# A change to a kernel

A Trainium2 kernel in raw Bass. Each change is traced through the code before it is run; then its result is given, and at the end why.

## The inputs

From the reference program:

~~~python
D_MODEL = 2048
BATCH = 1
SEQ = 512
DEPTH = 1
D_MIX = D_MODEL
WIDTH_A = D_MIX // 2
WIDTH_B = D_MIX - WIDTH_A
CHUNK = 128
HEADS_A = 8
DH_A = WIDTH_A // HEADS_A
HEADS_B = 16
DH_B = WIDTH_B // HEADS_B
Q_BLOCK = 128
EPS = 1e-6
SPLIT_SIZES = (WIDTH_A, WIDTH_A, WIDTH_A, WIDTH_B, WIDTH_B, WIDTH_B, WIDTH_B, HEADS_B)
D_IN = sum(SPLIT_SIZES)
DEPTH_2 = 2
GRID_W = 64
CTX_LEN = 256
GLA_HEADS = 4
GLA_DK = 256
GLA_DV = 256
GLA_KEY_W = GLA_HEADS * GLA_DK
GLA_VAL_W = GLA_HEADS * GLA_DV
GLA_GATE_RANK = 16
GLA_TAU = 16.0
GLA_CHUNK = 64
CONV_W = D_MODEL // 2
CONV_K = 3
POOL_W = D_MODEL
POOL_WINDOWS = (2, 4, 8, 16)
POOL_GROUP = POOL_W // len(POOL_WINDOWS)
E_SIZES = (GLA_KEY_W, GLA_VAL_W, GLA_GATE_RANK, GLA_GATE_RANK, GLA_KEY_W, GLA_VAL_W,
           CONV_W, CONV_W, CONV_W, CONV_W)
E_IN = sum(E_SIZES)
E_STATE_COLS = GLA_KEY_W + GLA_VAL_W + 2 * GLA_GATE_RANK
E_MIX = GLA_VAL_W + CONV_W
O_IN = 2 * POOL_W
LN_EPS = 1e-5
_drawn_inputs = setup_inputs
def setup_inputs(seed=0):
    out = dict(first_inputs(seed))
    for name, value in second_inputs(seed + 1).items():
        if name != "x":
            out[name + "_2"] = value
    return out
def setup_inputs(seed=0):
    import zlib
    import numpy as np
    out = dict(_drawn_inputs(seed))
    spreads = {}
    factors = {'b_ada': 4.917,
     'ln_v_b': 8.0,
     'ctx_2': 8.0,
     'c_ctx_2': 8.0,
     'b_ada_2': 6.424,
     'w_gate_f_2': 8.0,
     'b_gate_f_2': 8.0,
     'w_gate_b_2': 8.0,
     'b_gate_b_2': 8.0,
     'gla_norm_w_2': 47.913,
     'pool_scale_2': 46.305}
    for name, (base, spread) in spreads.items():
        noise = np.random.default_rng([zlib.crc32(name.encode()), seed]).standard_normal(out[name].shape)
        drawn = base * np.exp(spread * noise) if base else spread * noise
        out[name] = jnp.asarray(drawn.astype(out[name].dtype))
    for name, factor in factors.items():
        out[name] = (out[name] * factor).astype(out[name].dtype)
    return out
~~~

## The kernel

This version passes the check below. Parts that the changes do not touch are left out, as marked.

~~~python
import numpy as np
import concourse.bass as bass
from concourse import mybir
P = 128
D = 2048
S = 512
SC = 256
KT = D // P
GC = 512
NT = S // P
NTC = SC // P
EPS, LN_EPS = 1e-6, 1e-5
# ... lines 13 to 22 left out
def plan():
    g = []
    def add(name, w, col, n, mode, operand, kt=KT, tile0=0, tok=S, width=GC):
        for i in range(n):
            g.append(dict(name=name, i=i, n=n, w=w, col=col + GC * i, width=width, mode=mode,
# ... lines 28 to 42 left out
    add("ek", E_IN, GC, 1, "T", 3)
# ... lines 44 to 52 left out
    for i in range(4):
        g.append(dict(name="pool", i=i, n=4, w=f"w_pool_2.{i}", col=0, width=GC, mode="T", operand=6,
# ... lines 55 to 58 left out
    for n, x in enumerate(g):
# ... lines 60 to 74 left out
VEC = {}
_at = 0
for _n, _k in (("c", 16), ("c2", 16), ("cc", 16), ("norm_g", 16), ("final_g", 16), ("b_ada", 144),
               ("ln_g", 32), ("ln_b", 32), ("gla_w", 2), ("conv", 24), ("pool_s", 16)):
    VEC[_n] = _at
# ... lines 80 to 86 left out
assert KT in [T_HEAD + sum(T_LEVEL[:n + 1]) for n in range(len(LEVELS))]
# ... lines 88 to 92 left out
def first_use(operand):
    return next(n for n, x in enumerate(GROUPS) if x["operand"] == operand)
# ... lines 95 to 128 left out
START_RING, SLABS, SLAB = 6, 4, 4
AT_VA, AT_K, AT_V, AT_WST, AT_BS, AT_F, AT_FQ = 2048, 6144, 10240, 14336, 15360, 16384, 16896
AT_NEGF, AT_LOGIT, AT_PT, AT_OTOK, AT_QST, AT_KST = 2048, 3072, 4096, 5120, 14336, 15360
AT_XRES, AT_SQ, AT_RSTD, AT_SUM, AT_QSUM = 2048, 4096, 8192, 12544, 13568
AT_MR, AT_SHIFT, AT_MEAN, AT_MSQ = 6144, 6656, 7168, 7680
# ... lines 134 to 141 left out
AT_OUT = 8704
ARENA = 17408
class Build:
    def __init__(self, nc, A, out):
# ... lines 146 to 151 left out
        self.Y = sb("Y", [P, KT, S])
        self.w_raw = sb("w_raw", [P, RAW, 2, GC])
        self.w_hi = sb("w_hi", [P, RING, GC], f32r)
        self.w_lo = sb("w_lo", [P, RING, GC], f32r)
        self.a_raw = sb("a_raw", [P, 2, 2, GC])
        self.acc = sb("acc", [P, 2, 2, GC])
        self.const = sb("const", [P, N_CONST])
        self.masks = sb("masks", [P, len(LEVELS), P], u8)
        self.vec = sb("vec", [P, NVEC])
# ... lines 161 to 165 left out
        self.ps = nc.alloc_psum_tensor("ps", [P, 8, GC], f32)
# ... lines 167 to 182 left out
    def at(self, word, *shape):
        n = 1
        for k in shape:
            n *= k
        assert word + n <= ARENA, (word, shape)
        v = self.arena[:, word:word + n]
        if len(shape) == 2:
            v = v.rearrange("p (a b) -> p a b", a=shape[0])
        if len(shape) == 3:
            v = v.rearrange("p (a b c) -> p a b c", a=shape[0], b=shape[1])
        return v
    def sem(self, name):
        if name not in self.sems:
            self.sems[name] = self.nc.alloc_semaphore(name)
        return self.sems[name]
# ... lines 198 to 216 left out
def sync_program(B, sp):
    A, sem, at = B.A, B.sem, B.at
    sp.dma_start(B.const[:, :], A["const"]).then_inc(sem("const_in"), 16)
    sp.dma_start(at(AT_X_TOK, NT, D), A["x"][0].rearrange("(n p) d -> p n d", p=P)).then_inc(sem("x_in"), 16)
    ring = at(AT_START, START_RING, 2, GC)
    w_ada = A["w_ada"][0].rearrange("(k p) (h n) -> p k h n", p=P, h=3)
    for n in range(SLABS * KT):
# ... lines 224 to 226 left out
        sp.dma_start(ring[:, n % START_RING, :, :], w_ada[:, kt, 0:2, slab * GC:(slab + 1) * GC])\
# ... lines 228 to 233 left out
    c = GROUPS[FIRST["f"]]["part"] * GC
    for m in range(KT // 2):
# ... lines 236 to 240 left out
        sp.dma_start(ring[:, n % START_RING, :, :], w_part[:, 2 * m:2 * m + 2, c:c + GC])\
# ... lines 242 to 245 left out
    def weights(n, m, r=0):
# ... lines 247 to 252 left out
        if by_blocks(g):
            block, half = divmod(m, 2)
            sp.dma_start(B.w_raw[:, slot, :, :].rearrange("p a (k c) -> p (a k) c", c=P),
                         B.weight(g)[:, 8 * half:8 * half + 8, g["col"] + block * P:g["col"] + (block + 1) * P])\
# ... lines 257 to 262 left out
    def modulation(n, m):
# ... lines 264 to 268 left out
        c = part % 12 * GC
# ... lines 270 to 273 left out
        sp.dma_start(B.a_raw[:, m % 2, :, :], src[:, 2 * m:2 * m + 2, c:c + GC]).then_inc(B.a_in[m % 2], 16)
    def stream(n, middle=None):
        pairs = GROUPS[n]["kt"] // 2
        before = n and GROUPS[n - 1]["part"] is not None
# ... lines 278 to 310 left out
    def attention_turn(r, k):
# ... lines 312 to 317 left out
        for m in range(KT // 2):
            slot = (g["kc"] // 2 + m) % RAW
            sp.wait_ge(sem("lo_done"), r * 16 + (g["kc"] + 2 * m - 2 * RAW + 2))
            sp.dma_start(B.w_raw[:, slot, :, :],
                         B.weight(g)[:, 2 * m:2 * m + 2, r * GC + g["col"]:r * GC + g["col"] + GC])\
# ... lines 323 to 342 left out
    def head_turn(i):
        g = GROUPS[FIRST["beside"]]
        for m in range(KT):
            slot = (g["kc"] // 2 + m) % RAW
            sp.wait_ge(sem("lo_done"), i * 32 + (g["kc"] + 2 * m - 2 * RAW + 2))
            col = g["col"] + m // 8 * GC
            cols = slice(col, col + GC) if isinstance(i, int) else bass.ds(i * 2 * GC + col, GC)
# ... lines 350 to 383 left out
    for n, name in enumerate(names):
# ... lines 385 to 399 left out
        if name == "f":
            sp.wait_ge(sem("op_tile"), KT)
            sp.wait_ge(sem("va_used"), 4 * SLABS)
            for r, v in enumerate(("ln_v_g", "ln_v_b")):
                sp.dma_start(at(TMP, 2, 1024)[:, r, :], A[v].to_broadcast([P, 1024])).then_inc(sem("ln_rows_in"), 16)
        if name == "q" and g["i"] == 0:
            sp.wait_ge(sem("f_summed"), 1)
            sp.dma_start(B.f_sp, B.arena[96:112, AT_F:AT_F + S]).then_inc(sem("f_spilled"), 16)
            sp.wait_ge(sem("f_spilled"), 16)
            for b in range(NT):
                sp.dma_start(at(AT_FQ, NT, HEADS_B)[:, b, :],
                             B.f_sp[:, b * P:(b + 1) * P].rearrange("h p -> p h")).then_inc(sem("f_cols_in"), 16)
        if name in ("wo1", "wo2", "wo3") and not by_blocks(g):
            residual(n)
        if name == "wo1" and g["i"] == 2:
            sp.dma_start(at(AT_CTOK, NTC, D), A["ctx_2"][0].rearrange("(n p) d -> p n d", p=P)).then_inc(sem("ctx_in"), 16)
        if name == "cr":
            sp.wait_ge(sem("gates_cleared"), 1)
# ... lines 418 to 423 stand in the diff
    sp.wait_ge(sem("out_done"), 64)
def gate_weights(B, sp, dst, cols, signal):
    for d, (w, b) in enumerate((("w_gate_f_2", "b_gate_f_2"), ("w_gate_b_2", "b_gate_b_2"))):
        sp.dma_start(dst[16 * d:16 * d + 16, d, :], B.A[w][0][:, cols]).then_inc(signal, 16)
        sp.dma_start(dst[32:33, d, :], B.A[b][0:1, cols]).then_inc(signal, 16)
N_ROW_LOADS = 12
# ... lines 430 to 435 stand in the diff
        if b >= RAW:
            pool.wait_ge(sem("va_used"), b - RAW + 1)
        pool.dma_start(B.w_raw[:, b % RAW, :, :],
                       B.weight(GROUPS[g])[:, kt:kt + 2, GROUPS[g]["col"]:GROUPS[g]["col"] + GC])\
            .then_inc(B.va_in[b % RAW], 16)
    queries = at(AT_QST, 2, S)
    pool.wait_ge(sem("mixed"), HEADS_A)
    nc.gpsimd.memset(queries[DH_B:P, 0, :], 0.0)
    nc.gpsimd.memset(queries[0:DH_B, 1, :], 0.0)
    for h in range(HEADS_B):
        rows = slice(DH_B * (h % 2), DH_B * (h % 2 + 1))
        if h >= 2:
            pool.wait_ge(sem("scores"), 4 * (h - 1) + 1)
        nc.gpsimd.tensor_copy(queries[rows, h % 2, :], B.Y[rows, 8 + h // 2, :])
        nc.gpsimd.drain().then_inc(sem("queries_in"), 1)
    n = FIRST["wo1"]
    pool.wait_ge(B.bank_free[n % 2], n // 2 + 1)
    nc.gpsimd.memset(at(AT_WGC, 1, 2048)[0:33, 0, :], 0.0)
    nc.gpsimd.drain()
    nc.gpsimd.memset(B.arena[32:33, AT_RC:AT_RC + SC], 1.0)
    nc.gpsimd.drain()
    nc.gpsimd.memset(B.small[0:1, 95:96], 0.0).then_inc(sem("gates_cleared"), 1)
    pool.wait_ge(sem("states_out"), 1)
    nc.gpsimd.memset(at(AT_WG, 1, 512)[0:33, 0, :], 0.0)
    nc.gpsimd.drain()
# ... lines 461 to 466 stand in the diff
    loads = 0
    def vector(name, src):
        nonlocal loads
        k, n = VEC[name], src.shape[0]
        while n:
            r, q = divmod(k, P)
            m = min(n, P - q)
            act.dma_start(rows[q:q + m, r, :], src[0:m, :]).then_inc(sem("rows_in"), 16)
            loads += 1
            k, n = k + m, n - m
            src = src[m:, :] if n else src
    cut = lambda a: a.rearrange("(k p) -> k p", p=P)
    vector("c", cut(A["c"][0]))
# ... lines 480 to 484 left out
    VEC["b_ada_2"] = VEC["b_ada"] + 48
    vector("b_ada_2", A["b_ada_2"].rearrange("l (k p) -> (l k) p", p=P))
    vector("ln_g", A["ln_g_2"].rearrange("l (k p) -> (l k) p", p=P))
    vector("ln_b", A["ln_b_2"].rearrange("l (k p) -> (l k) p", p=P))
# ... lines 489 to 492 left out
def scalar_program(B, act):
    nc, sem, at, ps, Y = B.nc, B.sem, B.at, B.ps, B.Y
    ACT = mybir.ActivationFunctionType
    f32 = mybir.dt.float32
    Act = nc.scalar.activation
    def high_tile(c, width):
# ... lines 499 to 503 left out
        Act(B.w_hi[:, c % RING, 0:width], B.w_raw[:, raw, c % 2, 0:width], ACT.Copy).then_inc(sem("hi_done"), 1)
    def step(n, t):
        c, k, width = GROUPS[n]["kc"], GROUPS[n]["kt"], GROUPS[n]["width"]
        after = GROUPS[n + 1]["width"] if n + 1 < len(GROUPS) else 0
# ... lines 508 to 511 left out
    def ahead(n):
        c, k, width = GROUPS[n]["kc"], GROUPS[n]["kt"], GROUPS[n]["width"]
        after = GROUPS[n + 1]["width"] if n + 1 < len(GROUPS) else 0
        if k == KT and after == width and not early(n) and not split_behind(n, 0) \
                and GROUPS[n]["name"] not in ("wo1", "ck", "cv", "wo2", "wo3"):
            with act.Fori(0, 2) as r:
                for t in range(c + 4, c + 12):
# ... lines 519 to 522 left out
                    Act(B.w_hi[:, t % RING, 0:width], B.w_raw[:, raw, t % 2, 0:width],
                        ACT.Copy).then_inc(sem("hi_done"), 1)
# ... lines 525 to 547 left out
    def high_operand(k):
        Act(B.op_hi[:, k, :], Y[:, k, :], ACT.Copy).then_inc(sem("op_high"), 1)
    def last_tiles(operand):
        n = first_use(operand)
        step(n, 0)
        for j, k in enumerate(LAST_TILES[operand]):
            step(n, 1 + j)
            high_operand(k)
    def conv_ahead(n):
        for t in range(KT):
            high_tile(GROUPS[n]["kc"] + 4 + t, GC)
# ... lines 559 to 564 left out
    def split_hi(operand, src, tok=S, tiles=KT, ready=None):
# ... lines 566 to 568 left out
        for t in range(tiles):
            Act(B.op_hi[:, t, 0:tok], src(t), ACT.Copy).then_inc(sem("op_high"), 1)
            if 4 <= t < 4 + early(first_use(operand)):
                step(first_use(operand), t - 4)
    def context_operand(k):
# ... lines 574 to 580 left out
        Act(x, context_slot(ps, k), ACT.Identity, scale=B.mod[:, 160 + k:161 + k], bias=B.mod[:, 144 + k:145 + k])\
            .then_inc(sem("modulated"), 1)
        nc.scalar.drain()
        Act(B.op_hi[:, k, 0:SC], x, ACT.Copy).then_inc(sem("op_high"), 1)
# ... lines 585 to 601 left out
        Act(r, r, ACT.Exp, scale=-0.5).then_inc(sem("deviation"), 1)
# ... lines 603 to 612 left out
    def context_beside(n, t):
# ... lines 614 to 618 left out
        pair = lambda d, half: at(AT_TC + 2048 * d + 1024 * half, 2, GC)
        if place == ("ck", 0, 3):
            act.wait_ge(sem("variance"), 2)
            Act(at(AT_RSTD, S), at(AT_RSTD, S), ACT.Ln)
        if place == ("ck", 0, 4):
            nc.scalar.drain()
            Act(at(AT_RSTD, S), at(AT_RSTD, S), ACT.Exp, scale=-0.5).then_inc(sem("deviation"), 1)
        for d, at_tile in enumerate((6, 14)):
# ... lines 627 to 633 left out
            if place == (("ck", 0, 8), ("ck", 1, 0))[d]:
                nc.scalar.drain()
                Act(tc[:, d, :], tc[:, d, :], ACT.Ln, bias=1.0).then_inc(sem("ctx_log"), 1)
        for d, at_tile in enumerate((7, 11)):
# ... lines 638 to 642 left out
        if g["name"] == "cv" and not g["i"] and t in (1, 4, 7, 10):
            j = t // 3
            act.wait_ge(sem("normed"), j + 1)
            for k in range(4 * j, 4 * j + 4):
                scale = B.vec[:, VEC["final_g"] + k:VEC["final_g"] + k + 1]
                last = Act(Y[:, k, :], Y[:, k, :], ACT.Copy, scale=scale)
            last.then_inc(sem("scaled"), 1)
        states = at(AT_STO, 8, GC)
        if place == ("cv", 1, 9):
            act.wait_ge(sem("ctx_states"), 1)
            Act(states[:, 0:2, :], ps[:, 0:2, :], ACT.Copy)
            Act(states[:, 2:4, :], ps[:, 6:8, :], ACT.Copy).then_inc(sem("states_out"), 1)
        if place == ("ek", 0, 12):
            act.wait_ge(sem("ctx_states"), 2)
            Act(states[:, 4:8, :], ps[:, 4:8, :], ACT.Copy).then_inc(sem("states_out"), 1)
# ... lines 658 to 671 left out
    def deviation(k):
        act.wait_ge(sem("variance"), k + 3)
        r = at(AT_RSTD, S)
        Act(r, r, ACT.Ln, bias=B.eps[:, 0:1])
        nc.scalar.drain()
        Act(r, r, ACT.Exp, scale=-0.5).then_inc(sem("deviation"), 1)
    def stream_gain(k, t):
        g, b = (VEC[v] + 16 * k + t for v in ("ln_g", "ln_b"))
        return Act(Y[:, t, :], Y[:, t, :], ACT.Identity, scale=B.vec[:, g:g + 1], bias=B.vec[:, b:b + 1])
    def normed_operand():
        n = first_use(5)
        act.wait_ge(sem("w_used"), GROUPS[n]["kc"])
        for t in range(KT):
            act.wait_ge(sem("tile_normed"), t + 1)
# ... lines 686 to 688 left out
            Act(x, Y[:, t, :], ACT.Identity, scale=B.mod[:, 112 + t:113 + t], bias=B.mod[:, 96 + t:97 + t])
            nc.scalar.drain()
            Act(B.op_hi[:, t, :], x, ACT.Copy).then_inc(sem("op_high"), 1)
# ... lines 692 to 702 left out
    Act(B.vec[:, :], ps[:, 0, 0:NVEC], ACT.Copy)
    nc.scalar.drain()
    Act(B.vec[:, 0:48], B.vec[:, 0:48], ACT.Silu).then_inc(sem("vec_ready"), 1)
    for t in range(KT):
        act.wait_ge(sem("turned"), t + 1)
        Act(Y[:, t, :], ps[:, 1 + t % 4, :], ACT.Copy).then_inc(sem("x_turned"), 1)
    norm()
    for slab in range(SLABS):
        for t in range(SLAB):
            k = SLAB * slab + t
            act.wait_ge(sem("modulated"), k + 1)
            Act(B.op_hi[:, k, :], slab_input(B, slab)[:, t, :], ACT.Copy).then_inc(sem("op_high"), 1)
    for c in range(4):
        high_tile(c, GROUPS[FIRST["f"]]["width"])
    for n, g in enumerate(GROUPS):
# ... lines 718 to 727 left out
        if name == "va":
            va = at(AT_VA, NT, 1024)[:, :, i * GC:(i + 1) * GC]
# ... lines 730 to 742 left out
        bank = 4 * (n % 2)
# ... lines 744 to 747 left out
        if name == "f":
# ... lines 749 to 751 left out
            Act(f, ps[96:112, bank, :], ACT.Identity, bias=B.bf[96:112, :]).then_inc(free, 1)
# ... lines 753 to 757 left out
            Act(f2, f2, ACT.Ln, bias=1.0).then_inc(sem("f_log"), 1)
            act.wait_ge(sem("value_variance"), 1)
            Act(B.small[:, 0:4], B.small[:, 0:4], ACT.Sqrt).then_inc(sem("value_deviation"), 1)
        if name == "q":
            if i == 0:
                act.wait_ge(sem("spilled"), 16)
            Act(Y[:, 8 + 4 * i:12 + 4 * i, :], banks, ACT.Copy, scale=DH_B ** -0.5).then_inc(free, 1)
        if name == "k":
            Act(at(AT_K, 8, S)[:, 4 * i:4 * i + 4, :], banks, ACT.Copy).then_inc(free, 1)
        if name == "v":
            Act(at(AT_V, NT, 1024)[:, :, i * GC:(i + 1) * GC], banks, ACT.Copy).then_inc(free, 1)
# ... lines 769 to 781 left out
        if name == "cr":
            Act(B.arena[0:32, AT_RC:AT_RC + SC], ps[0:32, bank, 0:SC], ACT.Copy).then_inc(free, 1)
        if name == "ck":
            Act(at(AT_KC, NTC, 1024)[:, :, i * GC:(i + 1) * GC], ps[:, bank:bank + 2, :], ACT.Copy).then_inc(free, 1)
        if name == "cv":
            Act(at(AT_VC, NTC, 1024)[:, :, i * GC:(i + 1) * GC], ps[:, bank:bank + 2, :], ACT.Copy).then_inc(free, 1)
            if i == 1:
                from_mod(3)
        if name == "r":
            act.wait_ge(sem("gates_cleared"), 2)
            Act(B.arena[0:32, AT_RT:AT_RT + S], ps[0:32, bank, :], ACT.Copy).then_inc(free, 1)
        if name == "ek":
            act.wait_ge(sem("spilled"), 80)
            Act(Y[:, 4 * i:4 * i + 4, :], banks, ACT.Copy).then_inc(free, 1)
        if name == "eq":
            Act(Y[:, 8 + 4 * i:12 + 4 * i, :], banks, ACT.Copy, scale=DK ** -0.5).then_inc(free, 1)
        if name == "ev":
            Act(at(AT_VE, NT, 1024)[:, :, i * GC:(i + 1) * GC], banks, ACT.Copy).then_inc(free, 1)
        if name == "gt":
            Act(at(AT_GATE, KT, S)[:, 4 * i:4 * i + 4, :], banks, ACT.Silu).then_inc(free, 1)
        if name == "egb" and i == 1:
            act.wait_ge(sem("mixer_out"), 2)
            last_tiles(4)
        if name in ("wo2", "wo3") and i == 3:
            last_square(name == "wo3", 3)
            deviation(name == "wo3")
        if name == "wo2" and i == 3:
            normed_operand()
        if name == "pool" and i == 3:
# ... lines 811 to 825 stand in the diff
            out_taken(j - 1)
    out_taken(3)
OUT_BANK = 4 * ((len(GROUPS) - 1) % 2)
CONV_AT = [(0, 9), (0, 12), (0, 15), (1, 1), (1, 4), (1, 7), (1, 10), (1, 13)]
MOD_OPERANDS = {0: 0, 2: 16, 3: 32}
def modulated(operand):
    return MOD_OPERANDS[operand]
UNITS = NT * HEADS_B
def attention_scalar(B, act):
    nc, sem, at, ps, Y = B.nc, B.sem, B.at, B.ps, B.Y
    ACT = mybir.ActivationFunctionType
    Act = nc.scalar.activation
    logit, p_t = at(AT_LOGIT, 2, S), at(AT_PT, 2, S)
# ... lines 839 to 842 left out
    def high_to(tiles):
        nonlocal made
        while made < tiles:
# ... lines 846 to 849 left out
            Act(B.w_hi[:, c % RING, :], B.w_raw[:, c // 2 % RAW, c % 2, :], ACT.Copy).then_inc(sem("hi_done"), 1)
            made += 1
    def pair_out(q):
        act.wait_ge(sem("o_turned"), q + 3)
        Act(Y[:, 8 + q, :], ps[:, 6, :], ACT.Copy).then_inc(sem("o_taken"), 1)
    for u in range(UNITS + 1):
        if u < UNITS:
            w = P * (u % 4 + 1)
            act.wait_ge(sem("logits"), u + 9)
            Act(logit[:, u % 2, 0:w], logit[:, u % 2, 0:w], ACT.Exp, bias=B.small[:, 8 + u % 2:9 + u % 2],
# ... lines 860 to 862 left out
        if u >= 1:
# ... lines 864 to 866 left out
            Act(p_t[:, (u - 1) % 2, 0:w], ps[:, 6, 0:w], ACT.Copy).then_inc(sem("p_taken"), 1)
# ... lines 868 to 882 left out
def gla_scalar(B, act):
    nc, sem, at, ps, Y = B.nc, B.sem, B.at, B.ps, B.Y
    ACT = mybir.ActivationFunctionType
    Act = nc.scalar.activation
    M, tmp, G, E = at(AT_M, 2, 2, S), at(TMP, 4, S), at(AT_G, 2, S), at(AT_E, 2, S)
    am = at(AT_AM, NT, S)
# ... lines 889 to 895 left out
    with act.Fori(0, GLA_HEADS) as i:
        made = 4
        def high_to(tiles):
            nonlocal made
            while made < tiles:
# ... lines 901 to 904 left out
                Act(B.w_hi[:, c % RING, :], B.w_raw[:, c // 2 % RAW, c % 2, :], ACT.Copy).then_inc(sem("hi_done"), 1)
                made += 1
        def leave(k):
# ... lines 908 to 910 left out
            for b in range(4):
                Act(out[:, b, :], ps[:, b, :], ACT.Copy).then_inc(sem("beside_left"), 1)
        act.wait_ge(sem("heads_done"), i + 1)
        act.sem_inc(sem("scalar_passed"), 1)
        Act(at(AT_VH, NT, DK), at(AT_VE, NT, 1024)[:, :, bass.ds(i * DK, DK)], ACT.Copy)
        Act(M[:, 0, :, :], Y[:, bass.ds(i * 2, 2), :], ACT.Copy)
        Act(M[:, 1, :, :], Y[:, bass.ds(i * 2 + 8, 2), :], ACT.Copy).then_inc(sem("head_staged"), 1)
# ... lines 918 to 921 left out
        Act(tmp, tmp, ACT.Exp, scale=-1.0)
        high_to(6)
        nc.scalar.drain()
        for d in range(2):
            Act(tmp[:, 2 * d:2 * d + 2, :], tmp[:, 2 * d:2 * d + 2, :], ACT.Ln, bias=1.0).then_inc(sem("g_log"), 1)
# ... lines 927 to 945 left out
        for j in range(NT):
            if j:
                last = Act(am[:, j, 0:P * j], ps[:, 4 + j, 0:P * j], ACT.Copy)
            if j < NT - 1:
                last = Act(am[:, j, P * (j + 1):S], ps[:, 4 + j, P * (j + 1):S], ACT.Copy)
# ... lines 951 to 959 left out
        Act(at(AT_R, 1, S), at(AT_R, 1, S), ACT.Exp, scale=-0.5).then_inc(sem("o_deviation"), 1)
# ... lines 961 to 963 left out
def tensor_program(B, pe):
    nc, sem, at, ps, Y = B.nc, B.sem, B.at, B.ps, B.Y
# ... lines 966 to 975 left out
    def block_products(g, n, slot, t, low, taken=None):
        block, quarter = divmod(t, 4)
        if taken is not None:
            pe.wait_ge(sem("part_taken"), taken)
        dst = ps[:, 4 * (n % 2) + block, :]
# ... lines 981 to 991 left out
        bank = 4 * (n % 2)
# ... lines 993 to 1065 left out
        bank = 4 * ((n + 1) % 2)
# ... lines 1067 to 1087 left out
    def context_logits(d):
# ... lines 1089 to 1096 left out
        for t in range(NTC):
            for c in range(2):
                last = mm(ps[:, CONTEXT_BANKS[2 * t + c], :], r_c[0:33, t * P:(t + 1) * P],
                          wg[0:33, d, c * GC:(c + 1) * GC], start=True, stop=True)
        last.then_inc(sem("ctx_logits"), 1)
    def context_sums(d):
# ... lines 1103 to 1105 left out
        la = at(AT_LAC + 2048 * d, 4, GC)
# ... lines 1107 to 1134 left out
    def turn_context(t):
# ... lines 1136 to 1140 left out
        for k in (t, t + 1):
            for j in range(NTC):
                last = turn(context_slot(ps, k)[:, j * P:(j + 1) * P], at(AT_CTOK, NTC, D)[:, j, k * P:(k + 1) * P])
# ... lines 1144 to 1176 left out
    x_tok = at(AT_X_TOK, NT, D)
    for t in range(KT):
        if t >= 4:
            pe.wait_ge(sem("x_turned"), t - 3)
        for j in range(NT):
# ... lines 1182 to 1243 left out
    pe.wait_ge(sem("part_taken"), o - 1)
    pe.wait_ge(sem("part_tile"), KT * o)
    reduce_parts((o - 1) % 2, ps[:, 7, :], 1).then_inc(sem("part_summed"), 1)
    gla_tensor(B, pe, tile_products)
    run(F["egb"], 1)
    run(F["wo2"], 1)
    run(F["wo2"] + 2, 1)
    run(F["xp"], 1)
    run(F["xp"] + 2, 1)
    run(F["gt"], 1)
    run(F["gt"] + 2, 1)
    for i in range(4):
        group(F["pool"] + i)
# ... lines 1257 to 1266 stand in the diff
def mixer_tensor(B, pe, reduce_parts):
    nc, sem, at, ps, Y = B.nc, B.sem, B.at, B.ps, B.Y
    mm = nc.tensor.matmul
    for n in (FIRST["v"], FIRST["v"] + 1):
        pe.wait_ge(B.bank_free[n % 2], n // 2 + 1)
    o = ordinal(FIRST["v"] + 2)
    pe.wait_ge(sem("part_taken"), o - 1)
    pe.wait_ge(sem("part_tile"), KT * o)
    reduce_parts((o - 1) % 2, ps[:, 7, :]).then_inc(sem("part_summed"), 1)
    pe.wait_ge(sem("value_normed"), 2)
    for h in range(HEADS_A):
        if h == HEADS_A - 1:
            pe.wait_ge(sem("part_taken"), o)
        for b in range(NT):
            last = mm(ps[:, h, b * P:(b + 1) * P], at(AT_VA, NT, 1024)[:, b, h * P:(h + 1) * P],
# ... lines 1282 to 1288 left out
def attention_tensor(B, pe, tile_products):
    nc, sem, at, ps, Y = B.nc, B.sem, B.at, B.ps, B.Y
    mm = nc.tensor.matmul
    keys, v = at(AT_K, 8, S), at(AT_V, NT, 1024)
    logit, p_t, o_tok = at(AT_LOGIT, 2, S), at(AT_PT, 2, S), at(AT_OTOK, 2, NT, P)
# ... lines 1294 to 1301 left out
    def turn_outputs(q):
        pe.wait_ge(sem("o_scaled"), 8 * q + 10)
        for b in range(NT):
# ... lines 1305 to 1340 left out
def gla_tensor(B, pe, tile_products):
    nc, sem, at, ps = B.nc, B.sem, B.at, B.ps
    mm = nc.tensor.matmul
    M, tmp, G, E = at(AT_M, 2, 2, S), at(TMP, 4, S), at(AT_G, 2, S), at(AT_E, 2, S)
    am, vh, st = at(AT_AM, NT, S), at(AT_VH, NT, DK), at(AT_ST, 4, DK)
# ... lines 1346 to 1350 left out
    with pe.Fori(0, GLA_HEADS) as i:
# ... lines 1352 to 1374 left out
        for b in range(NT):
# ... lines 1376 to 1380 left out
        for n in range(len(LEVELS)):
# ... lines 1382 to 1385 left out
            for b in range(NT):
                block = slice(b * P, (b + 1) * P)
                for a in range(2):
                    last = mm(ps[:, 5 + n % 3, block], keys[:, a, block], queries[:, a, block],
# ... lines 1390 to 1395 left out
        for j in range(NT):
            for b in range(NT):
# ... lines 1398 to 1414 left out
        for a in range(2):
            cols = slice(a * P, (a + 1) * P)
            for j in range(NT):
# ... lines 1418 to 1428 left out
def vector_program(B, dve):
    nc, sem, at, ps, Y = B.nc, B.sem, B.at, B.ps, B.Y
    ALU, AX = mybir.AluOpType, mybir.AxisListType
    f32 = mybir.dt.float32
    V = nc.vector
    def low_tile(c, width):
# ... lines 1435 to 1437 left out
        V.tensor_tensor(B.w_lo[:, c % RING, 0:width], B.w_raw[:, c // 2 % RAW, c % 2, 0:width],
                        B.w_hi[:, c % RING, 0:width].bitcast(f32), ALU.subtract).then_inc(sem("lo_done"), 1)
    def part_tile(n, t):
        part, o = GROUPS[n]["part"], ordinal(n)
        vectors = [(VEC["c"] if part < 12 else VEC["c2"])] + ([VEC["cc"]] if ctx_part(part) else [])
# ... lines 1443 to 1445 left out
        else:
            k = SLABS * KT + t // 2
            dve.wait_ge(B.start_in[k % START_RING], 16 * (k // START_RING + 1))
            x = at(AT_START, START_RING, 2, GC)[:, k % START_RING, t % 2, :]
        if o or t:
            dve.wait_ge(sem("part_tile"), KT * o + t)
        for v, first in enumerate(vectors):
            col = B.vec[:, first + t:first + t + 1]
# ... lines 1454 to 1461 left out
        after = GROUPS[n + 1]["width"] if n + 1 < len(GROUPS) else 0
# ... lines 1463 to 1477 left out
    def ahead(n):
        g = GROUPS[n]
        c, k, width, part = g["kc"], g["kt"], g["width"], g["part"]
        after = GROUPS[n + 1]["width"] if n + 1 < len(GROUPS) else 0
        before = GROUPS[n - 1]["part"] if n else None
        if k == KT and after == width and not begun(n) and part is None and before is None and g["name"] != "egb" \
                and not split_behind(n, 0) and g["name"] not in ("ck", "cv", "wo3"):
            with dve.Fori(0, 2) as r:
                for t in range(8):
# ... lines 1487 to 1489 left out
                    V.tensor_tensor(B.w_lo[:, x % RING, 0:width], B.w_raw[:, x // 2 % RAW, x % 2, 0:width],
                                    B.w_hi[:, x % RING, 0:width].bitcast(f32), ALU.subtract).then_inc(sem("lo_done"), 1)
# ... lines 1492 to 1500 left out
    def conv_tile(j):
# ... lines 1502 to 1505 left out
        tap = [B.vec[:, VEC["conv"] + 8 * k + j:VEC["conv"] + 8 * k + j + 1] for k in range(3)]
# ... lines 1507 to 1511 left out
        V.scalar_tensor_tensor(out=v[:, :, 1:], in0=u[:, :, :-1], scalar=tap[0], in1=v[:, :, 1:],
                               op0=ALU.mult, op1=ALU.add)
        V.drain()
        V.scalar_tensor_tensor(out=v[:, :, :-1], in0=u[:, :, 1:], scalar=tap[2], in1=v[:, :, :-1],
                               op0=ALU.mult, op1=ALU.add)
# ... lines 1517 to 1524 left out
    def put_part(part, sums, col):
        bias = B.vec[:, VEC["b_ada"] + 4 * part:VEC["b_ada"] + 4 * part + 4]
        V.tensor_tensor(B.mod[:, col:col + 4], sums, bias, ALU.add)
# ... lines 1528 to 1530 left out
    def split_lo(t, src, tok=S, signal=True):
        V.tensor_tensor(B.op_lo[:, t, 0:tok], src, B.op_hi[:, t, 0:tok].bitcast(f32), ALU.subtract)\
# ... lines 1533 to 1563 left out
    def last_tiles(operand):
        n = first_use(operand)
        step(n, 0)
        for j, k in enumerate(LAST_TILES[operand]):
# ... lines 1568 to 1590 left out
    def statistics_beside(n, t):
# ... lines 1592 to 1595 left out
        if i == 1 and t == SHIFTED_AT:
            shift, y = at(AT_SHIFT, 1, S), Y[:, 0:4, :]
            dve.wait_ge(sem("shift_summed"), k + 1)
            V.tensor_scalar(shift[:, 0, :], ps[:, 4 * ((n + 1) % 2) + 2, :], -1.0 / GC, None, ALU.mult)
# ... lines 1600 to 1603 left out
        if i and t == SQUARED_AT:
# ... lines 1605 to 1610 left out
            if i == 3 and not k:
                b, gain = (B.vec[:, VEC[v]:VEC[v] + 16] for v in ("ln_b", "ln_g"))
# ... lines 1613 to 1616 left out
                V.tensor_tensor(scale, scale, gain, ALU.mult)
# ... lines 1618 to 1620 left out
        if by_blocks(g) and t in (6, 8, 12):
            block = (6, 8, 12).index(t)
            dve.wait_ge(sem("w_used"), g["kc"] + 4 * block + 4)
            V.drain()
            stream_added(n, block)
    def statistics(k):
        n = FIRST[("wo2", "wo3")[k]] + 3
        bank = 4 * ((n + 1) % 2)
        mean, msq, r = (at(w, S) for w in (AT_MEAN, AT_MSQ, AT_RSTD))
        dve.wait_ge(sem("summed"), k + 1)
        V.tensor_scalar(mean, ps[:, bank, :], 1.0 / D, None, ALU.mult)
        V.drain()
        V.tensor_tensor(msq, mean, mean, ALU.mult)
        V.drain()
        dve.wait_ge(sem("squares_summed"), 8 + k + 1)
        V.scalar_tensor_tensor(out=r, in0=ps[:, bank + 1, :], scalar=1.0 / D, in1=msq,
                               op0=ALU.mult, op1=ALU.subtract).then_inc(sem("variance"), 1)
        dve.wait_ge(sem("deviation"), k + 3)
        V.tensor_tensor(at(AT_MR, S), mean, r, ALU.mult)
        V.drain()
    def norm_tiles(first, count):
        y = Y[:, first:first + count, :]
        V.tensor_tensor(y, y, at(AT_RSTD, 1, S).to_broadcast([P, count, S]), ALU.mult)
# ... lines 1644 to 1649 stand in the diff
        norm_tiles(1, 1)
        for p in range(KT // 2):
            for t in (2 * p, 2 * p + 1):
                dve.wait_ge(sem("op_high"), KT * 5 + t + 1)
                split_lo(t, at(TMP, 4, S)[:, t % 4, :])
                if t % 2 == 0 and p + 1 < KT // 2:
                    norm_tiles(t + 2, 2)
            for t in (2 * p - 4, 2 * p - 3):
                if 0 <= t < early(n):
                    step(n, t)
    def stream_statistics(n, t):
        g = GROUPS[n]
        if not (g["name"] == "wo1" and g["i"] and t == SQUARED_AT or g["name"] == "ck" and not g["i"] and t == 0):
# ... lines 1663 to 1669 left out
    def stream_added(n, only=None):
# ... lines 1671 to 1687 left out
    def context_beside(n, t):
# ... lines 1689 to 1696 left out
        pair = lambda base, d, half: at(base + 2048 * d + 1024 * half, 2, GC)
        if place == ("ck", 0, 3):
            dve.wait_ge(sem("squares_summed"), 8)
            V.tensor_scalar(at(AT_RSTD, S), ps[:, 7, :], 1.0 / D, EPS, ALU.mult, ALU.add).then_inc(sem("variance"), 1)
        for j, chunk_at in enumerate(((0, 7), (0, 11), (1, 6), (1, 12))):
# ... lines 1702 to 1704 left out
        for d, gates_at in enumerate(((0, 9), (1, 2))):
            if place == ("ck",) + gates_at:
                dve.wait_ge(sem("ctx_log"), d + 1)
                for half in range(2):
                    last = V.scalar_tensor_tensor(out=pair(AT_LAC, d, half), in0=context_banks(ps, half), scalar=0.0,
                                                  in1=pair(AT_TC, d, half), op0=ALU.min, op1=ALU.subtract)
# ... lines 1711 to 1718 left out
    def norm_chunk(j):
        y = Y[:, 4 * j:4 * j + 4, :]
        V.tensor_tensor(y, y, at(AT_RSTD, 1, S).to_broadcast([P, 4, S]), ALU.mult).then_inc(sem("normed"), 1)
# ... lines 1722 to 1724 left out
    def accumulate(n):
        slab, kt = divmod(n, KT)
        sums = B.acc[:, slab % 2, :, :].rearrange("p v c -> p (v c)")
        col = B.vec[:, VEC["c"] + kt:VEC["c"] + kt + 1]
# ... lines 1729 to 1736 left out
    def slab_columns(slab):
        dve.wait_ge(sem("start_summed"), slab + 1)
        k = SLAB * slab
        bias = B.vec[:, VEC["b_ada"]:VEC["b_ada"] + 32].rearrange("p (v c) -> p v c", v=2)[:, :, k:k + SLAB]
        mod = B.mod[:, 0:32].rearrange("p (v c) -> p v c", v=2)[:, :, k:k + SLAB]
        V.tensor_tensor(mod, ps[:, 7, 0:2 * SLAB].rearrange("p (v c) -> p v c", v=2), bias, ALU.add)
        V.drain()
        V.scalar_tensor_tensor(out=B.mod[:, 16 + k:16 + k + SLAB], in0=B.mod[:, 16 + k:16 + k + SLAB], scalar=1.0,
                               in1=B.vec[:, VEC["norm_g"] + k:VEC["norm_g"] + k + SLAB], op0=ALU.add, op1=ALU.mult)
# ... lines 1746 to 1773 left out
    for n in range(SLABS * KT):
        slab, kt = divmod(n, KT)
        accumulate(n)
        if slab == 0:
# ... lines 1778 to 1786 left out
            if kt == 12:
                dve.wait_ge(sem("squares_summed"), 4)
                V.tensor_scalar(at(AT_RSTD_X, S), ps[:, 7, :], 1.0 / D, EPS, ALU.mult, ALU.add)\
# ... lines 1790 to 1819 left out
    for n, g in enumerate(GROUPS):
# ... lines 1821 to 1834 left out
        bank = 4 * (n % 2)
# ... lines 1836 to 1840 left out
        va = at(AT_VA, NT, 1024)
        if name == "f":
# ... lines 1843 to 1845 left out
            for b in range(NT):
                for h in range(2):
                    V.bn_stats(stats[:, b, 6 * h:6 * h + 6], va[:, b, h * GC:(h + 1) * GC])
            V.drain()
            for b in range(NT):
# ... lines 1851 to 1854 left out
        if name == "q" and i == 0:
# ... lines 1856 to 1858 left out
            for b in range(NT):
                V.tensor_scalar(va[:, b, :], va[:, b, :], B.small[:, 64 + 2 * b:65 + 2 * b], B.small[:, 4 + b:5 + b],
                                ALU.subtract, ALU.mult)
# ... lines 1862 to 1872 left out
        if name == "f":
            dve.wait_ge(sem("f_log"), 1)
            f = B.arena[96:112, AT_F:AT_F + S]
            V.scalar_tensor_tensor(out=f, in0=f, scalar=0.0, in1=B.arena[96:112, AT_FQ:AT_FQ + S],
                                   op0=ALU.min, op1=ALU.subtract)
# ... lines 1878 to 1881 left out
        if name == "v" and i == 1:
            take_part(g["part"], ps[:, 7, :], ordinal(n + 1))
            dve.wait_ge(sem("bs_in"), 16)
            for h in range(HEADS_A):
                dve.wait_ge(sem("mixing"), h + 1)
                V.tensor_tensor(Y[:, h, :].rearrange("p (b t) -> p b t", t=P),
                                ps[:, h, :].rearrange("p (b t) -> p b t", t=P),
                                at(AT_BS, HEADS_A, P)[:, h:h + 1, :].to_broadcast([P, NT, P]), ALU.add)\
# ... lines 1890 to 1902 left out
        if name in ("wo1", "wo2", "wo3"):
# ... lines 1904 to 1911 left out
            else:
                last.then_inc(free, 1)
            if k and i == 0:
                V.drain()
                s = at(AT_SUM, 2, S)
                V.tensor_tensor(s, Y[:, 0:2, :], Y[:, 2:4, :], ALU.add)
                V.drain()
                add_pair(AT_SUM)
                V.drain().then_inc(sem("shift_added"), 1)
            if k and i in (1, 2):
                V.drain().then_inc(sem("centred"), 1)
                add_tiles(AT_SUM, Y[:, 4 * i:4 * i + 4, :])
            if k and i == 3:
                statistics(k - 1)
# ... lines 1926 to 1935 stand in the diff
            dve.wait_ge(sem("spilled"), 80 + 16 * (i + 1))
            V.drain()
            pool_vector(B, dve, i, banks, free, lambda t: step(n + 1, t))
        if name == "pool":
            if i == 0:
                m = FIRST["gt"] + 3
                for k in (m - 1, m):
                    dve.wait_ge(B.bank_free[k % 2], k // 2 + 1)
            for t in range(4):
                f = 4 * i + t
                last = V.scalar_tensor_tensor(out=Y[:, f, :], in0=ps[:, bank + t, :],
                                              scalar=B.vec[:, VEC["pool_s"] + f:VEC["pool_s"] + f + 1],
                                              in1=at(AT_GATE, KT, S)[:, f, :], op0=ALU.mult, op1=ALU.mult)
            last.then_inc(free, 1)
            if i == 3:
                last_tiles(7)
def attention_vector(B, dve):
    nc, sem, at, ps, Y = B.nc, B.sem, B.at, B.ps, B.Y
    ALU, AX = mybir.AluOpType, mybir.AxisListType
    V = nc.vector
    logit, neg_f, f_col, o_tok = at(AT_LOGIT, 2, S), at(AT_NEGF, 2, S), at(AT_FQ, NT, HEADS_B), at(AT_OTOK, 2, NT, P)
# ... lines 1957 to 1961 left out
    def low_to(tiles):
        nonlocal made
        while made < tiles:
# ... lines 1965 to 1967 left out
            V.tensor_tensor(B.w_lo[:, c % RING, :], B.w_raw[:, c // 2 % RAW, c % 2, :],
                            B.w_hi[:, c % RING, :].bitcast(mybir.dt.float32), ALU.subtract)\
# ... lines 1970 to 1977 left out
    for u in range(UNITS + 2):
        if u < UNITS:
# ... lines 1980 to 1986 left out
            V.scalar_tensor_tensor(out=L, in0=neg_f[:, h % 2, 0:w], scalar=f_col[:, b, h:h + 1],
                                   in1=ps[:, 4 + u % 2, 0:w], op0=ALU.subtract, op1=ALU.add)\
# ... lines 1989 to 2011 left out
def gla_vector(B, dve):
    nc, sem, at, ps, Y = B.nc, B.sem, B.at, B.ps, B.Y
    ALU = mybir.AluOpType
    V = nc.vector
    M, tmp, G, E = at(AT_M, 2, 2, S), at(TMP, 4, S), at(AT_G, 2, S), at(AT_E, 2, S)
    am = at(AT_AM, NT * NT, P)
    am_diag = am[:, 0:NT * NT:NT + 1, :]
# ... lines 2019 to 2024 left out
    with dve.Fori(0, GLA_HEADS) as i:
        made = 4
        def low_to(tiles):
            nonlocal made
            while made < tiles:
# ... lines 2030 to 2032 left out
                V.tensor_tensor(B.w_lo[:, c % RING, :], B.w_raw[:, c // 2 % RAW, c % 2, :],
                                B.w_hi[:, c % RING, :].bitcast(mybir.dt.float32), ALU.subtract)\
# ... lines 2035 to 2040 left out
        V.scalar_tensor_tensor(out=tmp[:, 0:2, :], in0=ps[:, 4:6, :], scalar=0.0, in1=tmp[:, 0:2, :],
                               op0=ALU.min, op1=ALU.subtract).then_inc(sem("logits_read"), 1)
# ... lines 2043 to 2047 left out
        V.scalar_tensor_tensor(out=tmp[:, 2:4, :], in0=ps[:, 6:8, :], scalar=0.0, in1=tmp[:, 2:4, :],
                               op0=ALU.min, op1=ALU.subtract)
# ... lines 2050 to 2061 left out
        both = Y.rearrange("p (w t) s -> p w t s", w=2)[:, :, bass.ds(i * 2, 2), :]
        def distance(n):
# ... lines 2064 to 2071 left out
            V.tensor_tensor(m[:, :, 0:h], x[:, :, h:h + 1].to_broadcast([P, 4 * S // (2 * h), h]), x[:, :, 0:h],
                            ALU.subtract)
            V.tensor_tensor(keys[:, :, h:2 * h], e[:, :, h:2 * h],
                            e[:, :, h:h + 1].to_broadcast([P, 2 * S // (2 * h), h]), ALU.subtract)
            V.tensor_tensor(queries[:, :, h:2 * h], g[:, :, h:2 * h],
                            g[:, :, h:h + 1].to_broadcast([P, 2 * S // (2 * h), h]), ALU.subtract)\
                .then_inc(sem("distances"), 1)
        def take(n):
# ... lines 2080 to 2083 left out
            V.copy_predicated(am_diag, B.masks[:, n:n + 1, :].to_broadcast([P, NT, P]),
# ... lines 2085 to 2087 left out
        for n in range(len(LEVELS)):
# ... lines 2089 to 2091 left out
            if n == 0:
                V.tensor_tensor(am_diag, ps[:, 4, :].rearrange("p (b t) -> p b t", t=P),
                                B.eye2.unsqueeze(1).to_broadcast([P, NT, P]), ALU.mult)
# ... lines 2095 to 2103 left out
        V.tensor_tensor(t8(M[:, 1, :, :]), t8(G), ends(0), ALU.subtract)
        V.tensor_tensor(t8(tmp[:, 0:2, :]), t8(E), ends(1), ALU.subtract).then_inc(sem("block_distances"), 1)
# ... lines 2106 to 2122 left out
        for n, (x, b, d, k) in enumerate(((M[:, 1, :, :], 0, 0, 1), (M[:, 0, :, :], 3, 0, 2),
# ... lines 2124 to 2136 left out
        for a in range(2):
            V.scalar_tensor_tensor(out=Y[:, bass.ds(i * 2 + a, 1), :], in0=ps[:, 4 + a:5 + a, :],
                                   scalar=B.vec[:, VEC["gla_w"] + a:VEC["gla_w"] + a + 1], in1=R.unsqueeze(1),
# ... lines 2140 to 2143 left out
def pool_vector(B, dve, i, banks, free, step):
    nc, sem, at, Y = B.nc, B.sem, B.at, B.Y
    ALU = mybir.AluOpType
    V = nc.vector
# ... lines 2148 to 2163 left out
    for r in range(GRID_R):
        a, b = max(r - window // 2, 0), min(r + window - window // 2, GRID_R)
        V.tensor_tensor(out[:, :, r, :], sums[:, :, b, :], sums[:, :, a, :], ALU.subtract)
    V.drain()
    step(3)
    for r in range(GRID_R):
        a, b = max(r - window // 2, 0), min(r + window - window // 2, GRID_R)
        last = V.scalar_tensor_tensor(out=out[:, :, r, :], in0=out[:, :, r, :], scalar=1.0 / (b - a),
                                      in1=g[:, :, r, :], op0=ALU.mult, op1=ALU.subtract)
# ... lines 2173 to 2175 left out
def model_kernel(nc, A, out):
    B = Build(nc, A, out)
    with nc.Block() as block:
        @block.sync
# ... lines 2180 to 2182 left out
        @block.gpsimd
        def _(pool):
            pool_program(B, pool)
        @block.scalar
        def _(act):
            scalar_program(B, act)
        @block.vector
        def _(dve):
            vector_program(B, dve)
        @block.tensor
# ... lines 2193 to 2211 left out
def kernel(**inputs):
# ... lines 2213 to 2221 left out
    out = nc.dram_tensor("out_0", (1, S, D), mybir.dt.float32, kind="ExternalOutput").ap()
    model_kernel(nc, A, out)
    return _run(nc, [feeds], core_ids=[0]).results[0]["out_0"]
~~~

## The check

Each version is built for the chip and then run in the instruction-level simulator with its race detector on. The run must end, and the outputs must be finite and agree with the reference within bounds. A version can fail by a data race, a semaphore race, a deadlock, NaN or inf, wrong values, a read of memory that it has not written, or a refusal by the build. The simulator fills memory that was never written with NaN and refuses most reads of bytes that still belong to an earlier tile. The race detector takes semaphore waits and drains, with what follows from them, as order. Queue order serves between TensorE's matmuls and transposes, except in the row-tile case below; on another engine it does not order a compute instruction's write after an earlier compute instruction's read, whatever the distance. It also counts as data races, when nothing orders them, two engines on one PSUM bank and 32-partition quadrant, reads included; two matmuls from different row tiles of one tiling mode into one bank and quadrant; and two Pool instructions in which different Q7 cores both read or both write the same 16 partitions, the cores being counted from each operand's start partition. A wait on an engine's compute instruction covers its earlier compute instructions. Most reads of SBUF or PSUM bytes last written under another tensor's name are refused, padding included.

## Change 1, to the kernel above

~~~diff
--- before.py
+++ after.py
@@ -418,6 +418,7 @@
             gate_weights(B, sp, at(AT_WGC, 2, 1024), slice(0, 1024), sem("ctx_gates_in"))
     for j in range(4):
         sp.wait_ge(sem("out_rows"), j + 1)
+        sp.wait_ge(sem("out_taken_vector"), j + 1)
         cols = slice(j * GC, (j + 1) * GC)
         sp.dma_start(B.out[0].rearrange("(t p) d -> p t d", p=P)[:, :, cols], at(AT_OUT, NT, D)[:, :, cols])\
             .then_inc(sem("out_done"), 16)
@@ -430,6 +431,7 @@
 LAG = 3
 def pool_program(B, pool):
     nc, sem, at = B.nc, B.sem, B.at
+    ALU = mybir.AluOpType
     pool.wait_ge(sem("acc_step"), 6)
     for b in range(4 * SLABS):
         g, kt = va_block(b)
@@ -461,6 +463,17 @@
     nc.gpsimd.memset(B.arena[32:33, AT_RT:AT_RT + S], 1.0)
     nc.gpsimd.drain()
     nc.gpsimd.memset(B.small[0:1, 95:96], 0.0).then_inc(sem("gates_cleared"), 1)
+    pool.wait_ge(sem("mean_scaled"), 1)
+    for j in range(4):
+        t = 4 * j + 2
+        y = B.Y[:, t, :]
+        gain, bias = (B.vec[:, VEC[v] + 16 + t:VEC[v] + 17 + t] for v in ("ln_g", "ln_b"))
+        nc.gpsimd.tensor_tensor(y, y, at(AT_RSTD, S), ALU.mult)
+        nc.gpsimd.drain()
+        nc.gpsimd.tensor_tensor(y, y, at(AT_MR, S), ALU.subtract)
+        nc.gpsimd.drain()
+        nc.gpsimd.tensor_scalar(y, y, gain, bias, ALU.mult, ALU.add)
+        nc.gpsimd.drain().then_inc(sem("pool_scaled"), 1)
 def row_loads(B, act):
     A, sem = B.A, B.sem
     rows = B.Y[:, 15, :].rearrange("p (r c) -> p r c", c=P)
@@ -811,15 +824,14 @@
             act.wait_ge(free, n // 2 + 1)
             last_tiles(7)
     def out_taken(j):
-        for t in range(NT):
-            k = 4 * j + t
-            act.wait_ge(sem("out_turned"), k + 1)
-            Act(at(AT_OUT, NT, D)[:, t, j * GC:(j + 1) * GC], ps[:, OUT_BANK + k % 4, :], ACT.Copy)\
+        for t in range(NT - 1):
+            act.wait_ge(sem("out_turned"), 4 * j + t + 1)
+            Act(at(AT_OUT, NT, D)[:, t, j * GC:(j + 1) * GC], ps[:, OUT_BANK + t, :], ACT.Copy)\
                 .then_inc(sem("out_taken"), 1)
         nc.scalar.drain().then_inc(sem("out_rows"), 1)
     for j in range(4):
-        for t in range(4 * j, 4 * j + 4):
-            act.wait_ge(sem("tile_normed"), KT + t + 1)
+        for m, t in enumerate((4 * j, 4 * j + 1, 4 * j + 3)):
+            act.wait_ge(sem("tile_normed"), KT + 3 * j + m + 1)
             last = stream_gain(1, t)
         last.then_inc(sem("scaled"), 1)
         if j:
@@ -1257,10 +1269,12 @@
     run(F["wo3"], 2)
     for j in range(4):
         pe.wait_ge(sem("scaled"), 4 * 2 + j + 1)
+        pe.wait_ge(sem("pool_scaled"), j + 1)
         for t in range(NT):
-            k = 4 * j + t
-            if k >= 4:
-                pe.wait_ge(sem("out_taken"), k - 3)
+            if j and t < NT - 1:
+                pe.wait_ge(sem("out_taken"), 3 * (j - 1) + t + 1)
+            if j and t == NT - 1:
+                pe.wait_ge(sem("out_taken_vector"), j)
             for q in range(4):
                 last = turn(ps[:, OUT_BANK + k % 4, q * P:(q + 1) * P], Y[:, 4 * j + q, t * P:(t + 1) * P])
             last.then_inc(sem("out_turned"), 1)
@@ -1644,6 +1658,10 @@
         V.drain()
         V.tensor_tensor(y, y, at(AT_MR, 1, S).to_broadcast([P, count, S]), ALU.subtract)
         V.drain().then_inc(sem("tile_normed"), count)
+    def out_taken(j):
+        dve.wait_ge(sem("out_turned"), 4 * j + 4)
+        V.tensor_copy(at(AT_OUT, NT, D)[:, 3, j * GC:(j + 1) * GC], ps[:, OUT_BANK + 3, :])\
+            .then_inc(sem("out_taken_vector"), 1)
     def normed_operand():
         n = first_use(5)
         norm_tiles(0, 1)
@@ -1926,10 +1944,18 @@
             if name == "wo2" and i == 3:
                 normed_operand()
             if name == "wo3" and i == 3:
-                norm_tiles(0, 1)
-                norm_tiles(1, 1)
-                for t in range(2, KT, 2):
-                    norm_tiles(t, 2)
+                V.drain().then_inc(sem("mean_scaled"), 1)
+                for block in range(4):
+                    t = 4 * block
+                    if block:
+                        norm_tiles(t, 2)
+                    else:
+                        norm_tiles(0, 1)
+                        norm_tiles(1, 1)
+                    norm_tiles(t + 3, 1)
+                    if block:
+                        out_taken(block - 1)
+                out_taken(3)
         if name == "cv" and i == 1:
             modulate(3, 48, 64, y_tile, ready=scaled(1))
         if name == "xp":
~~~

### Trace

1. The hunks in order.
 - Sync: before each output DMA, an added wait `out_taken_vector` >= j+1.
 - Pool prologue: an `ALU` name only.
 - Pool end: wait `mean_scaled` 1, then for t = 2, 6, 10, 14 three operations on `B.Y[:, t, :]` with `AT_RSTD`, `AT_MR` and two `B.vec` columns; increments `pool_scaled`.
 - Scalar: `out_taken` copies rows t = 0..2 only, from `ps[:, OUT_BANK + t, :]`; the gains cover tiles 4j, 4j+1, 4j+3, with waits KT+3j+m+1 on `tile_normed`.
 - Tensor: adds `pool_scaled`, new bank-free waits, and deletes `k = 4 * j + t`.
 - Vector: a new `out_taken(j)` copying bank OUT_BANK+3 to row 3.
 - Vector, wo3: signals `mean_scaled`, norms 3 tiles per block, calls `out_taken`.

2. Sync. The waits are `out_rows` j+1 and `out_taken_vector` j+1. Scalar increments `out_rows` after a drain, once per j; Vector increments `out_taken_vector` once per j by the copy itself. The four row pieces of columns j*GC.. have rows 0..2 from Scalar and row 3 from Vector. Both writers are covered before the DMA reads. Closed.

3. Pool operands. All are SBUF: `B.Y`, `at(AT_RSTD, S)`, `at(AT_MR, S)`, `B.vec`. GpSimd cannot touch PSUM, and none of these is PSUM. Every operand starts at partition 0 over 128 partitions, so each Q7 core works on its own 16; a drain stands between each dependent pair. The column is `VEC["ln_g"] + 16 + t`, which equals `stream_gain(1, t)`'s `VEC[v] + 16 * k + t` with k=1. Legal, and the right gain.

4. Are RSTD and MR written before Pool reads them? `statistics(1)` waits `deviation` 4 (k+3 with k=1), raised by Scalar's Exp into `AT_RSTD`, then writes `AT_MR` and runs `V.drain()`. After it comes `V.drain().then_inc(sem("mean_scaled"), 1)`. Pool waits that value, so RSTD through Vector's wait and MR through the drain are ordered. Y was added to by Vector, whose work the drain covers. Readers for the sums and squares precede `summed` and `squares_summed`, both waited inside `statistics`. Closed.

5. Do Pool and Vector touch one tile? Vector: block 0 gives tiles 0, 1, 3; block 1 gives 4, 5, 7; block 3 gives 12, 13, 15. Pool has 2, 6, 10, 14. They are disjoint. Each block raises `tile_normed` by 3. Scalar waits, j=0: 17, 18, 19 for tiles 0, 1, 3; j=1: 20, 21, 22 for 4, 5, 7; j=3: 26, 27, 28. In block 1 the first pair raises 19 to 21 in one step, and both tiles 4 and 5 are drained by then. Tile 7 gives 22. Counts agree.

6. Could the new chain hang? Vector's block 1 norms first, then `out_taken(0)` waits `out_turned` 4. Tensor j=0 needs `scaled` 9 and `pool_scaled` 1, both supplied from block 0 and Pool's first turn. Scalar j=1 needs 22 from block 1's norms, which precede the Vector wait. Tensor j=1 t=0 needs `out_taken` 1, t=2 needs 3, t=3 needs `out_taken_vector` 1; Scalar supplies three after `out_turned` 1..3, Vector one after 4. At j=3: `out_taken` 7, 8, 9 and `out_taken_vector` 3. The last calls `out_taken(3)` drain the tail. No cycle.

7. Tensor's destination. The new loop has no assignment of `k`, yet the unchanged line is
`last = turn(ps[:, OUT_BANK + k % 4, q * P:(q + 1) * P], Y[:, 4 * j + q, t * P:(t + 1) * P])`.
Which k does this use? Inside the loop the variables are j, t and q only, so k is whatever `tensor_program` assigned earlier. The possible assignments lie in the unprinted lines 1182 to 1243 and 1257 onward. The printed part of the main body assigns t, j and i, among others, but not k. If k was never assigned in this function or the module, the name lookup fails while the kernel is built. If it was assigned, k is one constant, so b = k % 4 is fixed for all sixteen turns.

8. The constant case, run by hand. Readers use OUT_BANK+0, +1, +2 (Scalar) and +3 (Vector), while every turn writes OUT_BANK+b.
 - b=0: at j=0, t=0 raises `out_turned` 1, and Scalar starts reading bank +0. Tensor t=1 has no bank wait at j=0 (`if j and ...` is false) and writes bank +0. Nothing orders the two.
 - b=1: Scalar reads bank +1 after `out_turned` 2; Tensor t=2 writes it with no wait. Unordered.
 - b=2: Scalar reads bank +2 after `out_turned` 3; Tensor t=3 writes it with no wait. Unordered.
 - b=3: Vector reads bank +3 after `out_turned` 4. Tensor at j=1, t=0 waits `scaled` 10, `pool_scaled` 2 and `out_taken` 1. `scaled` 10 follows `tile_normed` 22, which Vector raises before `out_taken(0)`. None of them covers Vector's copy, so the write to bank +3 is unordered against that read.
 So every constant value gives Tensor a write against another engine's read in the same bank and quadrants. The Trainium skill's "PSUM — Partial Sum Buffer" page states that such a pairing raises a collision and is not arbitrated by the hardware.

9. Values in the same case: three of the four banks would hold old contents from before the loop rather than turned tiles, so outputs would also be wrong. That is only seen at the final comparison, after the race is reported.

10. Does Vector's own new copy stand up? `V.tensor_copy` reads one PSUM bank, fp32, and writes SBUF row 3 of `AT_OUT`, which starts at 8704. `AT_RSTD` ends at 8192+512 = 8704, and `AT_MR` is at 6144, so the copies do not overwrite what Pool or Vector still reads. Closed.

11. Weighing. The Pool split, counts and output DMA all hold. The fault is the deleted `k = 4 * j + t` with `k % 4` kept. With any leftover k, a PSUM race is certain on the ordering. A missing name would instead stop the build, and the unseen lines decide that; in a function of this length, with k as the usual tile index, a leftover value is likelier. Forecast: a data race on the output banks, with wrong values behind it.

Verdict before the run: it fails with a data race (chance of passing: 3 in 100).

### Result

The version failed with a data race.

~~~text
PsumBankConflict: PSUM bank conflict (core 0): Activation READ(ps) and the earlier PE WRITE(ps) both use PSUM bank 5, partitions 0-31, and nothing orders them: the earlier instruction is PE instruction #11342 and engine Activation is only synchronized with PE instructions through #11334.
Prior Instruction I-25755 :  PE Matmult out=[dt.float32@ps_set+2944:[[4096, 128], [1, 128]]] in=[dt.float32@const_set:[[1408, 128], [1, 128]], dt.float32@Y_set+1920:[[8192, 128], [1, 128]]] start_tensor_calc=True stop_tensor_calc=True is_transpose=True tile_size=(128, 128) tile_position=(0, 0)  update:S[out_turned]++1
Current Instruction I-5513 : ACT Activation wait:S[out_turned]>=2 out=[dt.float32@arena_set+10752:[[17408, 128], [1, 512]]] in=[dt.float32@ps_set+2560:[[4096, 128], [1, 512]], 0, 1, 0] func=ActivationFunctionType.Copy  update:S[out_taken]++1
~~~

## Trying a fix

Steps 7 and 8 found this, case b=1. `ps_set+2944` and `ps_set+2560` both lie in bank 5, so `OUT_BANK` is 4. `Y_set+1920` makes PE #11342 turn t=3, q=3 of j=0; Scalar's row-1 read waits only for `out_turned` 2. The destination needs `t`.

~~~diff
--- before.py
+++ after.py
@@ -1277,5 +1277,5 @@
                 pe.wait_ge(sem("out_taken_vector"), j)
             for q in range(4):
-                last = turn(ps[:, OUT_BANK + k % 4, q * P:(q + 1) * P], Y[:, 4 * j + q, t * P:(t + 1) * P])
+                last = turn(ps[:, OUT_BANK + t, q * P:(q + 1) * P], Y[:, 4 * j + q, t * P:(t + 1) * P])
             last.then_inc(sem("out_turned"), 1)
 def mixer_tensor(B, pe, reduce_parts):
~~~

Turn t now writes bank `OUT_BANK + t`, the bank its reader copies. From j=1 on, banks 0 to 2 wait for `out_taken` 3(j-1)+t+1 and bank 3 for `out_taken_vector` j, each the previous block's copy. No count or space changes. The remaining risk is a fault the early stop hid, in Pool's scalar-pointer operations or in the reuse of arena words by Vector's row 3; the printed order argues against both. Chance of passing: 88 in 100.

The patched version passed the check.

The run confirms that matching each turn's bank to its reader cures the fault, though the patched version was not run on a chip. It adds no order and gives up nothing of the change, neither Pool's tiles nor Vector's row. In the forecast, "banks 0 to 2" and "bank 3" are offsets from `OUT_BANK`: the PSUM banks are 4 to 6 and 7.

## Why change 1 failed

The check's rule decides: two engines on one PSUM bank and 32-partition quadrant need an order. Before the change, `k % 4` moved the turns over four banks, and from k = 4 on `out_taken` >= k-3 covered the copy that had last read the bank. The Trainium skill's "PSUM — Partial Sum Buffer" page says that colliding reads mostly return wrong data, so the fault would harm a chip too (not run).

The trace in hindsight. The forecast was right. Steps 7 and 8 decided it: the assignment to `k` is gone, and in the b=1 case "Scalar reads bank +1 after `out_turned` 2" while Tensor goes on writing that bank. The message names t = 3 as the writer, where the trace took t = 2; the t = 2 turns go to the same bank with no wait either, so both fit. One detail of step 7 is false: it counts the lines from 1257 onward as unprinted, but lines 1257 to 1266 stand in the diff, and after the change they assign no `k`. Its list of possible places is also too short: lines 966 to 975 and 1144 to 1176, left out between the header of `tensor_program` and the main body's first printed loop, could assign `k` as well, and so could left-out module code, though the step itself goes on to name the module. The forecast rests on neither detail. Step 7 left the origin of `k` to left-out lines, and step 11 guessed that "a leftover value is likelier"; the result settles that a value existed, with k % 4 = 1. The wrong values of step 9 come from the same stale name; the patched version takes its bank from `t` and passed the comparison with the reference.

To carry over. When a hunk rewrites a loop's waits and drops a local assignment, search the unchanged lines of that loop for the name: a stale Python value can still build, and here it sent every turn to one PSUM bank, while the new waits guard a different bank for each turn of a block.
